# A change to a kernel

A Trainium2 kernel in raw Bass. Each change is traced through the code before it is run; then its result is given, and at the end why.

## The inputs

From the reference program:

~~~python
D_MODEL = 1024
BATCH = 1
SEQ = 2048
DEPTH = 1
M_HEADS = 4
M_DH = D_MODEL // 8
M_W = M_HEADS * M_DH
M_CHUNK = 64
CONV_K = 4
F_HEADS = 8
F_DH = D_MODEL // 16
F_W = F_HEADS * F_DH
Q_BLOCK = 128
D_MIX = M_W + F_W
EPS = 1e-6
SPLITS = (M_W, M_W, M_W, M_W, M_W, M_HEADS, M_HEADS,
          F_W, F_W, F_W, F_W, F_HEADS)
SPLIT_IDX = [int(s) for s in np.cumsum(SPLITS)[:-1]]
D_IN = int(sum(SPLITS))
kernel_name = "hymba_mlstm_fox_adaln_layer"
_drawn_inputs = setup_inputs
def setup_inputs(seed: int = 0) -> dict:
    key = jax.random.key(seed)
    ks = jax.random.split(key, 16)
    f32 = jnp.float32
    x = jax.random.normal(ks[0], (BATCH, SEQ, D_MODEL), f32)
    c = jax.random.normal(ks[1], (BATCH, D_MODEL), f32)
    norm_g = 1.0 + 0.02 * jax.random.normal(ks[2], (DEPTH, D_MODEL), f32)
    w_ada = 0.5 * D_MODEL ** -0.5 * jax.random.normal(ks[3], (DEPTH, D_MODEL, 3 * D_MODEL), f32)
    b_ada = 0.02 * jax.random.normal(ks[4], (DEPTH, 3 * D_MODEL), f32)
    w_in = D_MODEL ** -0.5 * jax.random.normal(ks[5], (DEPTH, D_MODEL, D_IN), f32)
    conv_w = CONV_K ** -0.5 * jax.random.normal(ks[6], (DEPTH, CONV_K, 2 * M_W), f32)
    conv_b = 0.01 * jax.random.normal(ks[7], (DEPTH, 2 * M_W), f32)
    b_igate = 0.1 * jax.random.normal(ks[8], (DEPTH, M_HEADS), f32)
    b_fgate_m = (jnp.linspace(3.0, 6.0, M_HEADS, dtype=f32)[None, :]
                 + 0.1 * jax.random.normal(ks[9], (DEPTH, M_HEADS), f32))
    mlstm_norm_g = 1.0 + 0.02 * jax.random.normal(ks[10], (DEPTH, M_W), f32)
    b_fgate_f = (jnp.linspace(1.0, 5.0, F_HEADS, dtype=f32)[None, :]
                 + 0.1 * jax.random.normal(ks[11], (DEPTH, F_HEADS), f32))
    fox_qnorm_g = 1.0 + 0.02 * jax.random.normal(ks[12], (DEPTH, F_DH), f32)
    fox_knorm_g = 1.0 + 0.02 * jax.random.normal(ks[13], (DEPTH, F_DH), f32)
    w_out = D_MIX ** -0.5 * jax.random.normal(ks[14], (DEPTH, D_MIX, D_MODEL), f32)
    return {"x": x, "c": c, "norm_g": norm_g, "w_ada": w_ada, "b_ada": b_ada,
            "w_in": w_in, "conv_w": conv_w, "conv_b": conv_b, "b_igate": b_igate,
            "b_fgate_m": b_fgate_m, "mlstm_norm_g": mlstm_norm_g, "b_fgate_f": b_fgate_f,
            "fox_qnorm_g": fox_qnorm_g, "fox_knorm_g": fox_knorm_g, "w_out": w_out}
def setup_inputs(seed=0):
    import zlib
    import numpy as np
    out = dict(_drawn_inputs(seed))
    spreads = {}
    factors = {'norm_g': 6.396,
     'b_ada': 2.937,
     'conv_b': 64.0,
     'b_igate': 64.0,
     'mlstm_norm_g': 29.023,
     'fox_qnorm_g': 8.0,
     'fox_knorm_g': 8.0}
    for name, (base, spread) in spreads.items():
        noise = np.random.default_rng([zlib.crc32(name.encode()), seed]).standard_normal(out[name].shape)
        drawn = base * np.exp(spread * noise) if base else spread * noise
        out[name] = __import__('jax').numpy.asarray(drawn.astype(out[name].dtype))
    for name, factor in factors.items():
        out[name] = (out[name] * factor).astype(out[name].dtype)
    return out
~~~

## The kernel

This version passes the check below. Parts that the changes do not touch are left out, as marked.

~~~python
import math
from contextlib import ExitStack
import concourse.bass as bass
from concourse import mybir
F32 = mybir.dt.float32
F32R = mybir.dt.float32r
ALU = mybir.AluOpType
ACT = mybir.ActivationFunctionType
AX_X = mybir.AxisListType.X
P = 128
D_MODEL = 1024
SEQ = 2048
EPS = 1e-6
KT = D_MODEL // P
TT = SEQ // P
NB = 512
TB = SEQ // NB
M_HEADS, M_DH = 4, 128
F_HEADS, F_DH = 8, 64
M_W, F_W = M_HEADS * M_DH, F_HEADS * F_DH
CONV_K = 4
M_GATES = 5 * M_W
F_Q = M_GATES + 2 * M_HEADS
F_GATES = F_Q + 4 * F_W
D_IN = F_GATES + F_HEADS
# ... lines 26 to 29 left out
ADA_ROWS = (CONV_K + 1) * 2 * M_HEADS + 2 + M_HEADS
# ... lines 31 to 33 left out
A_FV, A_MV, A_MO, A_MQ, A_MK, A_MZ, A_FZ = (i * M_HEADS for i in range(7))
COL_G, COL_WS, COL_EM = range(3)
NORM_GAIN = (CONV_K + 1) * 2 * M_HEADS + 2
# ... lines 37 to 40 left out
ROW_I, ROW_F, ROW_FF = 0, 32, 64
ROW_LOW = 16
GATE_ROWS = ROW_FF + ROW_LOW + F_HEADS
def modulate_and_project(nc, block, a, scratch, keep, fox):
    with ExitStack() as ctx:
# ... lines 46 to 48 left out
            return ctx.enter_context(nc.semaphore("a_" + name))
        params, qk_gain = keep["params"], keep["qk_gain"]
        w_land, w_hi, w_lo = keep["w_in_land"], keep["w_in_hi"], keep["w_in_lo"]
        h_hi = sb("h_hi", [P, KT, SEQ], F32R)
        with nc.sbuf_tensor("a_ada_rows", [P, KT, SEQ], F32) as ada_land:
            pass
        h_lo = sb("h_lo", [P, KT, SEQ], F32R)
        ident = keep["ident"]
        head_mean = sb("head_mean", [P, P], F32R)
        par_rows = keep["modulated"][0:PARAM_ROWS, 0, 0:P]
        gate_bias = sb("gate_bias", [GATE_ROWS, 1])
        wg_land = keep["modulated"][:, 1, 0:KT * (2 * M_HEADS + F_HEADS)].rearrange("p (k n) -> p k n", k=KT)
        w_view = a["w_in"][0].rearrange("(k p) n -> p k n", p=P)
        param_landed = keep["param_landed"]
        with ExitStack() as late:
            def lsb(name, shape, dt=F32):
                return late.enter_context(nc.sbuf_tensor("a1_" + name, shape, dt))
            w_gates = lsb("w_gates", [P, KT, GATE_ROWS], F32R)
            u_copy, work, stage = keep["u_copy"], keep["work"], keep["stage"]
            ps_u = late.enter_context(nc.psum_tensor("a1_ps_u", [P, 2, TB, NB], F32))
            RING = 4
            PIECES = ((0, 2), (2, 4), (4, 6), (6, 7), (7, 8))
            PAIRS_OF_TILES = TT // 2
            ring = [u_copy[:, 0], u_copy[:, 1], work[:, :], stage[:, 1]]
            ON_ACT = 2
            ada_rows = [ada_land[:, k, :] for k in range(KT)]
            ada_sum = stage[:, 0, :]
            x_pairs = [slot.rearrange("p (t d) -> p t d", t=2) for slot in ring]
            G_PAIRS = NB // P // 2
            c_rows = keep["modulated"][0:KT, 0, P:2 * P]
            c_cols = lsb("c_cols", [P, KT])
            one = lsb("one", [P, 1])
            scale = lsb("scale", [P, KT])
            gain = lsb("gain", [P, KT])
            shift = lsb("shift", [P, KT])
            sumsq = lsb("sumsq", [P, TT])
            rms = lsb("rms", [P, TT])
            rstd = lsb("rstd", [P, TT])
            squares = keep["squares"]
            unused = [squares[:, :, :], h_hi[:, KT - 2:, SEQ - NB:]]
            modulated = keep["modulated"]
            gate_sum = modulated[:, :, :].rearrange("p i n -> p (i n)")
            ps_h = [ps_u[:, 1, i, :] for i in range(2)]
# ... lines 92 to 98 stand in the diff
            wg_landed = sem("wg_landed")
            piece_landed = [sem(f"piece_landed{i}") for i in range(3)] + ada_landed
            ada_added = sem("ada_added")
            mod_psum = sem("mod_psum")
            x_scaled_act = sem("x_scaled_act")
            zeroed = sem("zeroed")
            eps_ready = sem("eps_ready")
            ident_ready = sem("ident_ready")
# ... lines 107 to 117 left out
            xt_psum = sem("xt_psum")
            h_hi_ready = sem("h_hi_ready")
            modulated_ready = sem("modulated_ready")
            split_done = sem("split_done")
            gates_psum = sem("gates_psum")
            gates_taken = sem("gates_taken")
# ... lines 124 to 127 left out
            HC = M_HEADS * CHUNKS
            assert F_HEADS * CHUNKS == P and CHUNK == P
# ... lines 130 to 133 left out
            neg_before = lsb("neg_before", [P, 1])
            m_col = lsb("m_col", [HC, 1])
            m_ends = lsb("m_ends", [M_HEADS, 2, CHUNKS])
            f_ends = lsb("f_ends", [F_HEADS, CHUNKS])
            m_next = lsb("m_next", [M_HEADS, CHUNKS + 1])
            f_next = lsb("f_next", [F_HEADS, CHUNKS + 1])
            decay = lsb("decay", [M_HEADS, CHUNKS])
            to_turn = pre_low[0:HC]
            hi_ready = sem("w_hi_ready")
            w_split = sem("w_split")
            wg_split = sem("wg_split")
            u_psum = sem("u_psum")
# ... lines 146 to 171 left out
            G = M_HEADS
            LOADS = ((2, 3 * G - 2, F_Q + 2 * P), (3 * G, 2 * G, 2 * M_W), (5 * G, 2 * G, 0), (7 * G, G, 4 * M_W),
                     (8 * G, G, F_Q + 3 * F_W))
# ... lines 175 to 177 left out
            PARTS = [slice(0, (TB - 1) * NB), slice((TB - 1) * NB, SEQ)]
            fox["after"] = {"u_psum": u_psum, "half_free": half_free, "stored": stored, "w_split": w_split,
# ... lines 180 to 182 left out
            def _(sp):
                ada_view = a["w_ada"][0].rearrange("(k p) n -> p k n", p=P)
                def load_piece(q):
                    first, end = PIECES[q]
                    sp.dma_start(ada_land[:, first:end, :], ada_view[:, first:end, 0:2 * D_MODEL]
                                 ).then_inc(piece_landed[q], 16)
                def load_x(i):
                    sp.dma_start(x_pairs[i % RING], a["x"][0, i * 2 * P:(i + 1) * 2 * P, :].rearrange("(t p) d -> p t d", p=P)
                                 ).then_inc(ring_landed[i % RING], 16)
# ... lines 192 to 211 stand in the diff
                for first, count, column in LOADS:
                    if first == TURN + G:
                        sp.wait_ge(stored, (TURN + 1) * 16)
                        load_ada(0)
                        load_ada(1)
                        for i in range(count):
                            if 2 <= i + 1 < KT:
                                sp.wait_ge(gate_added, i)
                                load_ada(i + 1)
                            sp.wait_ge(w_split, first + i - 1)
                            load_w(i % 2, column + i * P)
                        continue
                    with sp.Fori(0, count // 2) as n:
                        for par in range(2):
                            sp.wait_ge(w_split, n * 2 + par + first - 1)
                            load_w(par, (n * 2 + par) * P + column)
# ... lines 228 to 234 left out
                sp.wait_ge(w_split, END)
                for c in range(2):
                    load_fox_neg_f(sp, scratch, fox, 0, c)
                sp.wait_ge(u_psum, END)
# ... lines 239 to 244 left out
            def _(pool):
# ... lines 246 to 255 left out
                for h in range(HEADS_IN_TILE):
                    part = slice(h * F_DH, (h + 1) * F_DH)
                    pool.dma_start(par_rows[40:41, part], a["fox_qnorm_g"][:, :]).then_inc(param_landed, 16)
                    pool.dma_start(par_rows[41:42, part], a["fox_knorm_g"][:, :]).then_inc(param_landed, 16)
                pool.dma_start(par_rows[42:46, :],
                               a["mlstm_norm_g"].rearrange("b (j p) -> (b j) p", p=P)).then_inc(param_landed, 16)
                for i, row in enumerate((a["b_ada"][0:1, D_MODEL:2 * D_MODEL], a["b_ada"][0:1, 0:D_MODEL], a["norm_g"])):
                    pool.dma_start(par_rows[ADA_ROWS + i * KT:ADA_ROWS + (i + 1) * KT, :],
                                   row.rearrange("b (j p) -> (b j) p", p=P)).then_inc(param_landed, 16)
                for row, heads, name in ((ROW_I, M_HEADS, "b_igate"), (ROW_F, M_HEADS, "b_fgate_m"),
                                         (ROW_FF, F_HEADS, "b_fgate_f")):
                    pool.dma_start(gate_bias[row:row + heads, :], a[name].rearrange("b h -> h b")).then_inc(param_landed, 16)
                pool.affine_select(out=keep["mask"][:, :], in_=keep["mask"][:, :], compare_op=ALU.is_ge, fill=MASKED, base=0,
                                   pattern=[[-1, P]], channel_multiplier=1).then_inc(mask_ready, 1)
                for h in range(HEADS_IN_TILE):
                    part = slice(h * F_DH, (h + 1) * F_DH)
                    pool.wait_ge(ident_ready, h + 1)
                    pool.memset(head_mean[part, part].bitcast(F32), 1.0 / F_DH).then_inc(ident_ready, 1)
                pool.wait_ge(ident_ready, 1 + HEADS_IN_TILE)
                pool.wait_ge(finished, 1 + 2)
                pool.dma_start(scratch["gate_rows"], stage[0:GATE_ROWS, 0, :]).then_inc(stored, 16)
# ... lines 277 to 279 left out
                with pool.Fori(0, (TURN - NORM)) as n:
                    store(scratch["qkT"][:, bass.ds(n * P, P), :].rearrange("s p c -> p s c"), n + NORM, stage[:, :, :])
                def store_array(j):
                    store(scratch["arrays"][(j - TURN) * P:(j - TURN + 1) * P, :], j, stage[:, 0, :])
# ... lines 284 to 294 left out
                for kind, row, heads in ((FF, ROW_FF, F_HEADS), (F, ROW_F, M_HEADS), (I, ROW_I, M_HEADS)):
                    for buf, first in ((pre, row), (pre_low, row + ROW_LOW)):
                        pool.dma_start(buf[0:heads * CHUNKS, kind, :], scratch["gate_rows"][first:first + heads, :].rearrange(
# ... lines 298 to 331 left out
                with pool.Fori(2 * G, END - TURN - 1) as n:
                    store(scratch["arrays"][bass.ds(n * P, P), :], n + TURN, stage[:, 0, :])
                def store_last_tile():
                    for i, cols in enumerate(PARTS):
                        store(scratch["arrays"][(END - TURN - 1) * P:(END - TURN) * P, cols], END - 1 + i, stage[:, 0, cols])
                fox["store_last_tile"] = store_last_tile
            @block.vector
            def _(dve):
                dve.sem_inc(finished, 2)
                def split_w(par, n, j):
                    if n is not None:
                        dve.wait_ge(w_landed[par], n * 16)
                    dve.tensor_copy(w_hi[:, par], w_land[:, par]).then_inc(hi_ready, 1)
                    dve.wait_ge(hi_ready, j + 1)
                    dve.tensor_sub(w_lo[:, par], w_land[:, par], w_hi[:, par].bitcast(F32)).then_inc(w_split, 1)
                dve.memset(keep["eps"][:, :], EPS).then_inc(eps_ready, 1)
                dve.memset(w_gates[:, :, :].bitcast(F32), 0.0).then_inc(wg_split, 1)
# ... lines 349 to 353 left out
                def normalize(i):
                    inverse(i)
                    dve.wait_ge(rstd_ready, i + 1)
                    for t in range(2):
                        dve.tensor_scalar(x_pairs[i % RING][:, t], x_pairs[i % RING][:, t], rstd[:, 2 * i + t:2 * i + t + 1], None,
                                          ALU.mult).then_inc(x_scaled, 1)
                def split_h(b, k):
                    at = b * KT + k
                    cols = slice(b * NB, (b + 1) * NB)
                    dve.wait_ge(modulated_ready, at + 1)
                    dve.tensor_copy(h_hi[:, k, cols], modulated[:, k % 2]).then_inc(h_hi_ready, 1)
                    dve.wait_ge(h_hi_ready, at + 1)
                    dve.tensor_sub(h_lo[:, k, cols], modulated[:, k % 2], h_hi[:, k, cols].bitcast(F32)
                                   ).then_inc(split_done, 1)
# ... lines 368 to 370 left out
                inverse(1)
                dve.wait_ge(c_ready, 1)
                for q, (first, end) in enumerate(PIECES):
                    dve.wait_ge(piece_landed[q], 16)
                    for k in range(first, end):
                        if k == 0:
                            dve.tensor_scalar(ada_sum, ada_rows[k], c_cols[:, k:k + 1], None, ALU.mult).then_inc(ada_added, 1)
                        else:
# ... lines 379 to 394 stand in the diff
                inverse(3)
                dve.wait_ge(mod_psum, 1)
                dve.tensor_add(scale[:, :], ps_mod[:, 0:KT], params[:, ADA_ROWS:ADA_ROWS + KT]).then_inc(scale_ready, 1)
                dve.tensor_add(shift[:, :], ps_mod[:, KT:2 * KT], params[:, ADA_ROWS + KT:ADA_ROWS + 2 * KT]
                               ).then_inc(mod_ready, 1)
                dve.wait_ge(scale_ready, 1)
# ... lines 401 to 409 stand in the diff
                        split_w(1, 1, 1)
                dve.wait_ge(gates_taken, TB)
                dve.sem_inc(half_free, 1)
                dve.sem_inc(u_psum, 1)
                def begin(par, n, j, split=True):
                    dve.wait_ge(u_psum, j + 2)
                    if split:
                        split_w(par, n + 2, j + 2)
                def flat(par):
                    return ps_u[:, par].rearrange("p b n -> p (b n)")
                dve.wait_ge(gain_ready, 1)
                with dve.Fori(0, (TURN - NORM) // 2) as n:
                    for par in range(2):
# ... lines 423 to 425 left out
                        for b in range(TB):
                            cols = slice(b * NB, (b + 1) * NB)
                            dve.wait_ge(means_psum, j * TB + b)
                            dve.tensor_copy(squares[:, 0], work[:, cols]).then_inc(squares_hi, 1)
                            dve.wait_ge(squares_hi, j * TB + b + 1)
                            dve.tensor_sub(squares[:, 1], work[:, cols], squares[:, 0].bitcast(F32)).then_inc(squares_split, 1)
# ... lines 432 to 437 left out
                        dve.tensor_copy(stage[:, 0, :].bitcast(F32R), u_copy[:, par, :]).then_inc(stage_hi, 1)
                        dve.wait_ge(stage_hi, j + 1)
                        dve.tensor_sub(stage[:, 1, :].bitcast(F32R), u_copy[:, par, :],
                                       stage[:, 0, :]).then_inc(finished, 1)
                def turned(par, n, j):
# ... lines 443 to 445 left out
                    dve.tensor_copy(stage[:, 0, :], flat(par)).then_inc(finished, 1)
# ... lines 447 to 449 left out
                    if 0 <= k < KT:
                        dve.wait_ge(ada_landed[k % 2], (k // 2 + 2) * 16)
                        piece = stage[:, 1, k % 2 * D_MODEL:(k % 2 + 1) * D_MODEL]
# ... lines 453 to 476 left out
                def gate_carries():
# ... lines 478 to 480 left out
                    dve.tensor_tensor_scan(out=f_next[:, 1:], data0=ones[0:F_HEADS, 0:CHUNKS], data1=f_ends[:, :],
# ... lines 482 to 512 left out
                for kind, factor in ((0, 1.0), (1, float(M_DH) ** -0.5)):
                    with dve.Fori(0, G // 2) as n:
                        for par in range(2):
# ... lines 516 to 529 left out
                            dve.scalar_tensor_tensor(out=stage[:, 0, :], in0=work[:, :], scalar=factor,
                                                     in1=stage[:, 1, :], op0=ALU.mult, op1=ALU.mult).then_inc(finished, 1)
                def silu(par, n, j, split):
# ... lines 533 to 535 left out
                    dve.tensor_mul(stage[:, 0, :], flat(par), work[:, :]).then_inc(finished, 1)
# ... lines 537 to 542 left out
                def last_silu(i):
                    cols = PARTS[i]
# ... lines 545 to 547 left out
                    dve.tensor_mul(stage[:, 0, cols], flat(1)[:, cols], work[:, cols]).then_inc(finished, 1)
                fox["last_silu"] = last_silu
            @block.tensor
            def _(pe):
                def project(par, j, hi, lo, post=(), blocks=range(TB), between={}):
                    for k in range(KT):
# ... lines 554 to 556 left out
                        for b in blocks:
                            cols = slice(b * NB, (b + 1) * NB)
                            passes += [(b, hi, h_hi, cols), (b, hi, h_lo, cols)]
                        for b in blocks:
                            passes.append((b, lo, h_hi, slice(b * NB, (b + 1) * NB)))
                        for i, (b, w, h, cols) in enumerate(passes):
                            ins = pe.matmul(ps_u[:, par, b, :], w[:, k, :], h[:, k, cols], start=(k == 0 and i < 2 * len(blocks) and h is h_hi),
                                            stop=(k == KT - 1 and w is lo))
                            for first, last, step in post:
                                if first <= k <= last:
                                    slots = (last - first + 1) * len(passes)
                                    at = (k - first) * len(passes) + i
                                    step(1 - par, j - 1, range(at * TT // slots, (at + 1) * TT // slots))
                    ins.then_inc(u_psum, 1)
                def tile(par, j, post=()):
                    pe.wait_ge(w_split, j + 1)
                    pe.wait_ge(half_free, j + 1)
                    project(par, j, w_hi[:, par], w_lo[:, par], post)
                def head_means(par, j, tokens):
                    for t in tokens:
                        b, part = divmod(t, TT // TB)
                        if part < 2:
                            if part == 0:
                                pe.wait_ge(squares_split, j * TB + b + 1)
                            ins = pe.matmul(ps_u[:, par, b, :], head_mean[:, :], squares[:, part], start=(part == 0), stop=(part == 1))
                            if part == 1:
                                ins.then_inc(means_psum, 1)
                def turn(par, source, tokens):
                    view = ps_u[:, par].rearrange("p b (t n) -> p (b t) n", n=P)
# ... lines 586 to 599 left out
                def turn_x(b, k):
                    at = b * KT + k
                    if k == 0:
                        ready = x_scaled_act if b < ON_ACT else x_scaled
                        pe.wait_ge(ready, (b + 1 if b < ON_ACT else b + 1 - ON_ACT) * G_PAIRS * 2)
                    if b:
                        pe.wait_ge(modulated_ready, at - 1)
                    elif k >= len(ps_first):
                        pe.wait_ge(modulated_ready, k - len(ps_first) + 1)
                    for t in range(2 * G_PAIRS):
                        i = b * G_PAIRS + t // 2
# ... lines 611 to 640 stand in the diff
                pe.wait_ge(zeroed, 5)
                pe.wait_ge(ada_added, KT)
                for col in range(2 * KT):
# ... lines 644 to 657 stand in the diff
                    tile(0, n * 2 + 2, ((2, 5, head_means),))
                with pe.Fori(0, (CONV - TURN) // 2) as n:
                    tile(1, n * 2 + 1 + TURN, ((2, 4, turned),))
                    tile(0, n * 2 + 2 + TURN, ((2, 4, turned),))
                with pe.Fori(0, (END - CONV) // 2 - 1) as n:
                    tile(1, n * 2 + 1 + CONV)
                    tile(0, n * 2 + 2 + CONV)
                pe.wait_ge(w_split, END)
                pe.wait_ge(half_free, END)
                def last_tile(between):
                    project(1, END - 1, w_hi[:, 1], w_lo[:, 1], (), range(TB - 1), between)
                    project(1, END - 1, w_hi[:, 1], w_lo[:, 1], (), range(TB - 1, TB))
                fox["last_tile"] = last_tile
            @block.scalar
            def _(act):
                def copy(par, j, func=ACT.Copy):
                    act.wait_ge(u_psum, j + 2)
                    act.wait_ge(finished, j + 2)
                    return act.activation(u_copy[:, par, :], flat(par), func)
                def flat(par):
                    return ps_u[:, par].rearrange("p b n -> p (b n)")
                act.preload_act_table(ACT.Sqrt)
                act.wait_ge(eps_ready, 1)
                def root_mean_square(i):
                    act.wait_ge(ring_landed[i % RING], (i // RING + 1) * 16)
                    for t in range(2):
                        act.activation(unused[t], x_pairs[i % RING][:, t].rearrange("p (s n) -> p s n", s=2), ACT.Square,
                                       accum_out=sumsq[:, 2 * i + t:2 * i + t + 1]).then_inc(sumsq_ready, 1)
                    act.wait_ge(sumsq_ready, 2 * i + 2)
                    act.activation(rms[:, 2 * i:2 * i + 2], sumsq[:, 2 * i:2 * i + 2], ACT.Sqrt, bias=keep["eps"][:, 0:1],
                                   scale=1.0 / D_MODEL).then_inc(rms_ready, 1)
                def modulate(b, k):
                    at = b * KT + k
                    act.wait_ge(xt_psum, at + 1)
                    if at >= 2:
                        act.wait_ge(split_done, at - 1)
                    act.activation(modulated[:, k % 2], turned_x(b, k), ACT.Identity, bias=shift[:, k:k + 1],
# ... lines 695 to 719 stand in the diff
                act.sem_inc(finished, 1)
                act.preload_act_table_set("natural_log_exp_and_others")
                act.wait_ge(half_free, 2)
                act.activation(qk_gain[:, 0:G], params[:, 40:41].broadcast_to([P, G]), ACT.Copy,
                               scale=float(F_DH) ** -0.5)
                act.activation(qk_gain[:, G:2 * G], params[:, 41:42].broadcast_to([P, G]), ACT.Copy).then_inc(gain_ready, 1)
                with act.Fori(0, (TURN - NORM) // 2) as n:
                    for par in range(2):
# ... lines 728 to 731 left out
                        act.wait_ge(means_psum, (j + 1) * TB)
# ... lines 733 to 756 left out
                with act.Fori(0, G) as n:
                    for par in range(2):
# ... lines 759 to 761 left out
                        act.activation(work[:, :], flat(par), ACT.Identity,
# ... lines 763 to 765 left out
                        act.activation(stage[:, 1, :], work[:, :], ACT.Sigmoid).then_inc(sigmoid_ready, 1)
                def sigmoid(par, j, i, cols):
                    act.wait_ge(u_psum, j + 2 + i)
                    act.wait_ge(finished, j + 3)
                    act.activation(work[:, cols], flat(par)[:, cols], ACT.Sigmoid).then_inc(sigmoid_ready, 1)
                with act.Fori(0, (END - SILU) // 2 - 1) as n:
                    for par in range(2):
                        sigmoid(par, n * 2 + par + SILU, 0, slice(0, SEQ))
                sigmoid(0, END - 2, 0, slice(0, SEQ))
# ... lines 775 to 780 left out
def load_fox_k(sp, scratch, fox, pair, c):
    rows = slice(F_W + pair * P, F_W + (pair + 1) * P)
# ... lines 783 to 788 left out
def load_fox_v(sp, scratch, fox, half, pair):
    cols = slice(half * SEQ // 2, (half + 1) * SEQ // 2)
    sp.dma_start(fox["v_tok"][:, :, :, :].rearrange("p t h d -> p (t h d)")[:, cols],
                 scratch["arrays"][(A_FV + pair) * P:(A_FV + pair + 1) * P, cols]).then_inc(fox["v_landed"][half], 16)
def fox_z(fox, pair, J):
    return fox["first_z"] if (pair, J) == (0, 0) else fox["gate_z"][:, J * NB:(J + 1) * NB]
def load_fox_z(sp, scratch, fox, pair, J):
    cols = slice(J * NB, (J + 1) * NB)
    sp.dma_start(fox_z(fox, pair, J), scratch["arrays"][(A_FZ + pair) * P:(A_FZ + pair + 1) * P, cols]
                 ).then_inc(fox["z_landed"][J == TB - 1], 16)
def forgetting_heads(nc, block, a, scratch, keep, fox, w_land):
    with ExitStack() as ctx:
# ... lines 801 to 806 left out
        QT = NB // P
        GROUPS = TT // QT
        HP = HEADS_IN_TILE
        PAIRS = F_HEADS // HP
# ... lines 811 to 817 left out
        IN_W = W_LAND // BLOCK2
        REST = (HP * QT - IN_W) * BLOCK2
        after = fox["after"]
        probs_tail = keep["u_copy"]
        tail = probs_tail[:, :, :].rearrange("p h t -> p (h t)")
        FIRST_HEAD = P * QT * (QT + 1) // 2
# ... lines 824 to 826 left out
        stage_1 = keep["stage"][:, 1]
        probs_t = [sb("probs_t", [P, HP, NB])[:, :, :], heads(keep["work"][:, HP * NB:2 * HP * NB])]
        inv_wide = stage_1[:, 3 * NB:4 * NB].rearrange("p (r h d) -> p r h d", r=QT, h=HP)
        y_out = keep["stage"][:, 0, 0:2 * NB].rearrange("p (i c) -> p i c", i=2)
# ... lines 831 to 859 left out
        def probs(n, J, h, r, cols):
            if J == 3 and r == 0:
                return probs_tail[:, h, cols]
            if (n, J) == (0, 0):
                first = h * FIRST_HEAD + P * r * (r + 1) // 2
                return tail[:, first + cols.start:first + cols.stop]
            region = (n + (J == 2)) % 2
            width = (J + 1) * NB
            row = {0: h * QT + r, 1: h * QT + r, 2: h * QT + r, 3: (r - 2) * HP + h if r > 1 else h}[J]
            in_rest = J == 0 or (J == 2 and row >= IN_W) or (J == 3 and r == 1)
            first = (row - IN_W if J == 2 and in_rest else row) * width
            return (rests if in_rest else mains)[region][:, first + cols.start:first + cols.stop]
# ... lines 872 to 876 left out
        CHUNKS_OF = [(n, J, r, c, NB if c < J else (r + 1) * P, c == J)
                     for n in range(PAIRS) for J in range(GROUPS) for r in range(QT) for c in range(J + 1)]
        PER_PAIR = len(STEPS) // PAIRS
        LAST_CHUNK = [m for m, chunk in enumerate(CHUNKS_OF) if chunk[-1]]
# ... lines 881 to 885 left out
        USE_OF = {use: u for u, use in enumerate(USES)}
# ... lines 887 to 902 left out
        for n in range(1, PAIRS):
            at = (n - 1) * PER_PAIR
            POINTS += [(at + 24, n * PER_PAIR), (at + 36, n * PER_PAIR + 12), (at + 38, n * PER_PAIR + 12),
                       (at + 58.5, (n + 1) * PER_PAIR)]
        def produced(s):
            if s >= POINTS[-1][0]:
                return POINTS[-1][1]
            (s0, c0), (s1, c1) = next(pair for pair in zip(POINTS, POINTS[1:]) if pair[0][0] <= s < pair[1][0])
# ... lines 911 to 913 left out
        ROWS = [(m, (n, J, r, h, c * NB + width)) for m, (n, J, r, c, width, last) in enumerate(CHUNKS_OF) if last
                for h in range(HP)]
        first_rows = HP * QT
        EXPS, at = [], first_rows
        for s in range(len(STEPS)):
            following = STEPS[s + 1][:2] if s + 1 < len(STEPS) and STEPS[s + 1][2] == 0 else None
            here = []
            while at < len(ROWS):
                m, row = ROWS[at]
                ready = m < produced(s - 1) and len(here) < 2 and sum(x[-1] for x in here) + row[-1] <= WIDEST
                if not (ready or (following is not None and row[:2] == following)):
                    break
                here.append(row)
                at += 1
            EXPS.append(here)
        assert at == len(ROWS) and produced(-1) == QT
# ... lines 930 to 932 left out
        def _(sp):
            first_loads, load_late, load_carry, load_again, memory_rest = memory["sync"](sp)
            sp.wait_ge(after["u_psum"], U_TILES + 2)
# ... lines 936 to 997 left out
        def _(pool):
            pool.wait_ge(fox["mask_ready"], 1)
            for n in range(PAIRS):
                for J in range(GROUPS):
                    pool.wait_ge(landed[J], (n + 1) * FOX_LANDED)
                    for r in range(QT):
                        at = group_index(n, J) * QT + r
                        if (n, J, r) == (0, 1, QT - 1):
                            fox["store_last_tile"]()
                        if at >= QT:
                            pool.wait_ge(s_used, HP * (LAST_CHUNK[at - QT] + 1))
# ... lines 1009 to 1019 left out
        def _(pe):
            def scores(m):
                n, J, r, c, width, last = CHUNKS_OF[m]
# ... lines 1023 to 1026 left out
                rows = slice(r * P, (r + 1) * P)
                banks = [ps_s[:, m % SLOTS, h, :] for h in range(HP)]
                for q, k in ((HI, HI), (LO, HI), (HI, LO)):
                    for h in range(HP):
                        own = slice(h * F_DH, (h + 1) * F_DH)
# ... lines 1032 to 1035 left out
            def turn(n, J, kt):
                for h in range(HP):
# ... lines 1038 to 1041 left out
                    for r in range(columns_of(J, kt) // P, QT):
                        ins = pe.transpose(ps_t[:, u % T_BANKS, r * P:(r + 1) * P],
                                           probs(n, J, h, r, slice(kt * P, (kt + 1) * P)), ident[:, :])
# ... lines 1045 to 1053 left out
            def product(s, n, J, kt):
# ... lines 1055 to 1063 left out
                first = columns_of(J, kt)
                for h in range(HP):
                    ins = pe.matmul(ps_o[h * F_DH:(h + 1) * F_DH, first:], v_tok[:, kt, h, :],
                                    probs_t[s % 2][:, h, first:], start=(kt == 0), stop=(kt == key_tiles(J) - 1))
# ... lines 1068 to 1077 left out
            for s, step in enumerate(STEPS):
# ... lines 1079 to 1091 left out
        def _(dve):
            def logits(m):
                n, J, r, c, width, last = CHUNKS_OF[m]
                keys = slice(c * NB, c * NB + width)
                bias = diagonal(n, J, r) if last else neg_f[c]
                if last:
# ... lines 1098 to 1105 left out
                if last:
# ... lines 1107 to 1110 left out
            def copies(s):
                n, J, kt = STEPS[s]
                for h in range(HP):
                    u = USE_OF["probs", n, J, kt, h]
                    if on_vector(USES[u]):
                        first = columns_of(J, kt)
# ... lines 1117 to 1119 left out
                        dve.tensor_copy(probs_t[s % 2][:, h, first:], ps_t[:, u % T_BANKS, first:]
# ... lines 1121 to 1127 left out
            def gate(n, J):
# ... lines 1129 to 1132 left out
                else:
                    dve.wait_ge(z_landed[J == TB - 1], (n + 1) * (16 if J == TB - 1 else 3 * 16))
# ... lines 1135 to 1150 left out
            for s, (n, J, kt) in enumerate(STEPS):
# ... lines 1152 to 1165 left out
        def _(act):
            act.preload_act_table_set("natural_log_exp_and_others")
            memory_early, memory_rest = memory["scalar"](act)
            def exponential(n, J, r, h, width):
                act.wait_ge(max_ready, rows_before(n, J) + r * HP + h + 1)
                row = probs(n, J, h, r, slice(0, width))
                act.activation(row, row, ACT.Exp, bias=neg_max[:, J, h, r:r + 1],
                               accum_out=row_sum[:, J, r, h:h + 1]).then_inc(exp_ready, 1)
            def copies(s):
                n, J, kt = STEPS[s]
                for h in range(HP):
                    u = USE_OF["probs", n, J, kt, h]
                    if not on_vector(USES[u]):
                        first = columns_of(J, kt)
# ... lines 1180 to 1182 left out
                        act.activation(probs_t[s % 2][:, h, first:], ps_t[:, u % T_BANKS, first:], ACT.Copy
                                       ).then_inc(copied_by_act, 1)
            for m in range(produced(-1)):
                n, J, r, c, width, last = CHUNKS_OF[m]
                if last:
# ... lines 1188 to 1194 left out
            for s in range(len(STEPS)):
                due = s + 1 < len(STEPS) and STEPS[s + 1][2] == 0
                if due:
                    for row in EXPS[s]:
                        exponential(*row)
                if s + 1 < len(STEPS):
                    copies(s + 1)
                if not due:
                    for row in EXPS[s]:
                        exponential(*row)
# ... lines 1205 to 1207 left out
def memory_buffers(nc):
    H, W = M_HEADS, M_DH + 1
    with ExitStack() as ctx:
# ... lines 1211 to 1214 left out
        mem = {"w_hi": sb("w_hi", [P, KT, D_MODEL], F32R),
# ... lines 1216 to 1234 left out
        mem["w_lo"] = sb("w_lo", [P, KT, D_MODEL], F32R)
# ... lines 1236 to 1243 left out
def memory_heads_and_output(nc, ctx, a, scratch, keep, w_land, out, mem):
    def sem(name):
        return ctx.enter_context(nc.semaphore("m_" + name))
    H, W = M_HEADS, M_DH + 1
# ... lines 1248 to 1250 left out
    (w_hi, w_lo, y, ones, future, decay, m_prev, o_in, gate, v_in, state, scores, to_turn, den, stats, moments, rstd, result,
     gated, normed, z_in, g_max, w_in, diff, q_w, k_w, x_in, update) = (mem[name] for name in (
         "w_hi", "w_lo", "y", "ones", "future", "decay", "m_prev", "o_in", "gate", "v_in", "state", "scores", "to_turn", "den",
# ... lines 1254 to 1258 left out
    def at(i):
        return slice(i * W, (i + 1) * W)
    numerators = ps_m[:, 0:2, 0:2 * W].rearrange("p b (h w) -> p b h w", w=W)
    num = [ps_m[:, h // 2, at(h % 2)] for h in range(H)]
    new = [ps_m[:, 0, at(2)], ps_m[:, 1, at(2)], ps_m[:, 2, at(0)], ps_m[:, 2, at(1)]]
# ... lines 1264 to 1313 left out
    def sync_parts(sp):
        def tile_rows(first, c):
            return scratch["arrays"][first * P:(first + H) * P, bass.ds(c * CHUNK, CHUNK)].rearrange("(h p) t -> p h t", p=P)
# ... lines 1317 to 1326 left out
        def load_x(par, c):
            sp.dma_start(x_in[:, par, :], a["x"][0, bass.ds(c * CHUNK, CHUNK), :]).then_inc(x_landed[par], 16)
# ... lines 1329 to 1352 left out
        def main(fox_stored):
            load_late(1, 1)
            for par in range(2):
                load_x(par, par)
            for y_stored, count in fox_stored:
                sp.wait_ge(y_stored, count)
            reload_late(0, 2)
            with sp.Fori(0, CHUNKS // 2 - 2) as n:
                for par in range(2):
                    reload(1 - par, n * 2 + par + 3)
                    store(par, n * 2 + par)
                    load_x(par, n * 2 + par + 2)
# ... lines 1365 to 1369 left out
            for b in range(ON):
                cols = slice(b * NB, (b + 1) * NB)
                sp.wait_ge(last_added, b + 1)
                sp.dma_start(out[0, SEQ - CHUNK:, cols], result[:, 1, cols]).then_inc(last_stored, 16)
# ... lines 1374 to 1402 left out
    def tensor_parts(pe):
# ... lines 1404 to 1428 left out
        def products(par, c):
# ... lines 1430 to 1496 left out
    def vector_parts(dve):
        def low_weights(ks):
            for k in ks:
                dve.wait_ge(w_hi_ready, k + 1)
                dve.tensor_sub(w_lo[:, k, :], w_land[:, k, :], w_hi[:, k, :].bitcast(F32)).then_inc(w_ready, 1)
# ... lines 1502 to 1620 left out
        def main():
# ... lines 1622 to 1633 left out
            for b in range(ON):
                cols = slice(b * NB, (b + 1) * NB)
                dve.wait_ge(projected, CHUNKS + b)
                dve.tensor_mul(update[:, 1, cols], ps_out[:, b, :], gate[:, cols]).then_inc(out_taken, 1)
                dve.wait_ge(out_taken, 1 + CHUNKS + b)
                dve.tensor_add(result[:, 1, cols], update[:, 1, cols], x_in[:, 1, cols]).then_inc(last_added, 1)
        return early, main
    def scalar_parts(act):
        def high_weights(ks):
            for k in ks:
                act.activation(w_hi[:, k, :], w_land[:, k, :], ACT.Copy).then_inc(w_hi_ready, 1)
# ... lines 1645 to 1674 left out
        def main(w_landed, fox_stored):
            act.wait_ge(w_landed, 16)
            high_weights(range(6))
            for y_stored, count in fox_stored:
                act.wait_ge(y_stored, count)
# ... lines 1680 to 1694 left out
def layer(nc, a, out):
# ... lines 1696 to 1713 left out
    with ExitStack() as ctx:
        keep = {
            "params": ctx.enter_context(nc.sbuf_tensor("params", [P, PARAM_ROWS], F32)),
            "gate_cols": ctx.enter_context(nc.sbuf_tensor("gate_cols", [P, 3, M_HEADS, CHUNKS], F32)),
            "eps": ctx.enter_context(nc.sbuf_tensor("eps", [P, 1], F32)),
            "qk_gain": ctx.enter_context(nc.sbuf_tensor("qk_gain", [P, 2 * M_HEADS], F32)),
        }
        for name in ("param_landed", "stored"):
            keep[name] = ctx.enter_context(nc.semaphore(name))
        keep["w_in_land"] = ctx.enter_context(nc.sbuf_tensor("w_in_land", [P, 2, KT, P], F32))
        for name in ("w_in_hi", "w_in_lo"):
            keep[name] = ctx.enter_context(nc.sbuf_tensor(name, [P, 2, KT, P], F32R))
        fox = {"landed": [ctx.enter_context(nc.semaphore(f"fox_landed{i}")) for i in range(TB)]}
        keep["ident"] = ctx.enter_context(nc.sbuf_tensor("ident", [P, P], F32))
        mem = memory_buffers(nc)
        with ExitStack() as outer:
# ... lines 1730 to 1738 left out
            keep["modulated"] = osb("modulated", [P, 2, NB])
# ... lines 1740 to 1748 left out
            w_land = outer.enter_context(nc.sbuf_tensor("w_land", [P, KT, D_MODEL], F32))
# ... lines 1750 to 1772 left out
~~~

## The check

Each version is built for the chip and then run in the instruction-level simulator with its race detector on. The run must end, and the outputs must be finite and agree with the reference within bounds. A version can fail by a data race, a semaphore race, a deadlock, NaN or inf, wrong values, a read of memory that it has not written, or a refusal by the build. The simulator fills memory that was never written with NaN and refuses most reads of bytes that still belong to an earlier tile.

## Change 1, to the kernel above

~~~diff
--- before.py
+++ after.py
@@ -92,7 +92,8 @@
             ps_first = ps_h + [ps_u[:, 0, b, :] for b in range(1, TB)]
             def turned_x(b, k):
                 return ps_h[k % 2] if b else ps_first[k % len(ps_first)]
-            ps_mod, ps_gates = ps_u[:, 1, 2, :], ps_u[:, 1, 3, :]
+            ps_mod = ps_u[:, 1, 2, :]
+            ps_gates = [ps_u[:, 1, 3 - i, :] for i in range(2)]
             c_landed = sem("c_landed")
             ring_landed = [sem(f"ring_landed{i}") for i in range(RING)]
             ada_landed = [sem(f"ada_landed{i}") for i in range(2)]
@@ -192,20 +193,19 @@
                 def load_w(par, column):
                     sp.dma_start(w_land[:, par], w_view[:, :, bass.ds(column, P)]).then_inc(w_landed[par], 16)
                 sp.dma_start(c_rows[:, :], a["c"].rearrange("b (k p) -> (b k) p", p=P)).then_inc(c_landed, 16)
-                for i in range(PAIRS_OF_TILES):
-                    if i >= RING:
-                        sp.wait_ge(xt_psum, ((i - RING) // G_PAIRS + 1) * KT)
+                load_x(0)
+                load_x(1)
+                for q in range(len(PIECES)):
+                    load_piece(q)
+                load_x(2)
+                load_w(0, F_Q)
+                load_x(3)
+                sp.dma_start(wg_land[:, :, 0:2 * M_HEADS], w_view[:, :, M_GATES:F_Q]).then_inc(wg_landed, 16)
+                sp.dma_start(wg_land[:, :, 2 * M_HEADS:], w_view[:, :, F_GATES:D_IN]).then_inc(wg_landed, 16)
+                load_w(1, F_Q + P)
+                for i in range(RING, PAIRS_OF_TILES):
+                    sp.wait_ge(xt_psum, ((i - RING) // G_PAIRS + 1) * KT)
                     load_x(i)
-                    if i == 1:
-                        load_piece(0)
-                        load_piece(1)
-                        sp.dma_start(wg_land[:, :, 0:2 * M_HEADS], w_view[:, :, M_GATES:F_Q]).then_inc(wg_landed, 16)
-                        sp.dma_start(wg_land[:, :, 2 * M_HEADS:], w_view[:, :, F_GATES:D_IN]).then_inc(wg_landed, 16)
-                        load_w(0, F_Q)
-                        for q in range(2, len(PIECES)):
-                            load_piece(q)
-                    if i == 3:
-                        load_w(1, F_Q + P)
                 def load_ada(k):
                     sp.dma_start(stage[:, 1, k % 2 * D_MODEL:(k % 2 + 1) * D_MODEL],
                                  a["w_ada"][0, k * P:(k + 1) * P, 2 * D_MODEL:]).then_inc(ada_landed[k % 2], 16)
@@ -379,16 +379,6 @@
                             dve.wait_ge(ada_added, k)
                             dve.scalar_tensor_tensor(out=ada_sum, in0=ada_rows[k], scalar=c_cols[:, k:k + 1], in1=ada_sum,
                                                      op0=ALU.mult, op1=ALU.add).then_inc(ada_added, 1)
-                dve.wait_ge(wg_split, 1)
-                dve.wait_ge(wg_landed, 2 * 16)
-                for n, (row, first, count) in enumerate(((ROW_I, 0, M_HEADS), (ROW_F, M_HEADS, M_HEADS),
-                                                         (ROW_FF, 2 * M_HEADS, F_HEADS))):
-                    part = wg_land[:, :, first:first + count]
-                    hi = w_gates[:, :, row:row + count]
-                    dve.tensor_copy(hi, part).then_inc(wg_split, 1)
-                    dve.wait_ge(wg_split, 2 + 2 * n)
-                    dve.tensor_sub(w_gates[:, :, row + ROW_LOW:row + ROW_LOW + count], part, hi.bitcast(F32)
-                                   ).then_inc(wg_split, 1)
                 split_w(0, 1, 0)
                 dve.wait_ge(half_free, 1)
                 inverse(2)
@@ -401,9 +391,22 @@
                 dve.scalar_tensor_tensor(out=gain[:, :], in0=scale[:, :], scalar=1.0,
                                          in1=params[:, ADA_ROWS + 2 * KT:ADA_ROWS + 3 * KT],
                                          op0=ALU.add, op1=ALU.mult).then_inc(mod_ready, 1)
+                def split_gates():
+                    dve.wait_ge(wg_split, 1)
+                    dve.wait_ge(wg_landed, 2 * 16)
+                    for n, (row, first, count) in enumerate(((ROW_I, 0, M_HEADS), (ROW_F, M_HEADS, M_HEADS),
+                                                             (ROW_FF, 2 * M_HEADS, F_HEADS))):
+                        part = wg_land[:, :, first:first + count]
+                        hi = w_gates[:, :, row:row + count]
+                        dve.tensor_copy(hi, part).then_inc(wg_split, 1)
+                        dve.wait_ge(wg_split, 2 + 2 * n)
+                        dve.tensor_sub(w_gates[:, :, row + ROW_LOW:row + ROW_LOW + count], part, hi.bitcast(F32)
+                                       ).then_inc(wg_split, 1)
                 for b in range(TB):
                     for k in range(KT):
                         split_h(b, k)
+                        if (b, k) == (0, 0):
+                            split_gates()
                         if 0 < b < TB - 1 and k in (2, 5):
                             normalize((b + 1) * G_PAIRS + (k == 5))
                     if b == 1:
@@ -611,30 +614,30 @@
                         ins = pe.transpose(turned_x(b, k)[:, t * P:(t + 1) * P], x_pairs[i % RING][:, t % 2, k * P:(k + 1) * P],
                                            ident[:, :])
                     ins.then_inc(xt_psum, 1)
-                def first_products(b):
+                def first_products(at):
+                    b, k = divmod(at, KT)
                     cols = slice(b * NB, (b + 1) * NB)
-                    pe.wait_ge(split_done, (b + 1) * KT)
-                    pe.wait_ge(w_split, 1)
-                    for k in range(KT):
-                        for w, h in ((w_hi, h_hi), (w_hi, h_lo), (w_lo, h_hi)):
-                            last = k == KT - 1 and w is w_lo
-                            ins = pe.matmul(ps_u[:, 0, b, :], w[:, 0, k, :], h[:, k, cols],
-                                            start=(k == 0 and w is w_hi and h is h_hi), stop=last)
-                            if last and b == TB - 1:
-                                ins.then_inc(u_psum, 1)
-                            yield
-                    if b:
-                        pe.wait_ge(gates_taken, b)
-                    else:
+                    pe.wait_ge(split_done, at + 1)
+                    if at == 0:
+                        pe.wait_ge(w_split, 1)
+                    for w, h in ((w_hi, h_hi), (w_hi, h_lo), (w_lo, h_hi)):
+                        ins = pe.matmul(ps_u[:, 0, b, :], w[:, 0, k, :], h[:, k, cols],
+                                        start=(k == 0 and w is w_hi and h is h_hi), stop=(k == KT - 1 and w is w_lo))
+                    if at == TB * KT - 1:
+                        ins.then_inc(u_psum, 1)
+                def gate_products(at):
+                    b, k = divmod(at, KT)
+                    cols = slice(b * NB, (b + 1) * NB)
+                    if at == 0:
                         pe.wait_ge(wg_split, 7)
-                    for k in range(KT):
-                        for h in (h_hi, h_lo):
-                            ins = pe.matmul(ps_gates[0:GATE_ROWS], w_gates[:, k, :], h[:, k, cols],
-                                            start=(k == 0 and h is h_hi), stop=(k == KT - 1 and h is h_lo))
-                            if k == KT - 1 and h is h_lo:
-                                ins.then_inc(gates_psum, 1)
-                            yield
-                PER_TURN = 5 * KT // KT
+                    if k == 0 and b > 1:
+                        pe.wait_ge(gates_taken, b - 1)
+                    for i, h in enumerate((h_hi, h_lo)):
+                        ins = pe.matmul(ps_gates[b % 2][0:GATE_ROWS], w_gates[:, k, :], h[:, k, cols],
+                                        start=(k == 0 and i == 0), stop=(k == KT - 1 and i == 1))
+                    if k == KT - 1:
+                        ins.then_inc(gates_psum, 1)
+                LAG = 4
                 ahead = len(ps_first)
                 for k in range(ahead):
                     turn_x(0, k)
@@ -644,14 +647,14 @@
                     first = (D_MODEL + col * P) % (2 * D_MODEL)
                     ins = pe.matmul(ps_mod[:, col:col + 1], ada_sum[:, first:first + P], one[:, :], start=True, stop=True)
                 ins.then_inc(mod_psum, 1)
-                for b in range(TB + 1):
-                    products = first_products(b - 1) if b else iter(())
-                    for k in range(KT):
-                        if b < TB and (b or k >= ahead):
-                            turn_x(b, k)
-                        for _ in range(PER_TURN):
-                            next(products, None)
-                    next(products, None)
+                done = 0
+                for at in range(ahead, TB * KT + LAG):
+                    if at < TB * KT:
+                        turn_x(*divmod(at, KT))
+                    while done <= at - LAG:
+                        first_products(done)
+                        gate_products(done)
+                        done += 1
                 pe.wait_ge(ident_ready, 1 + HEADS_IN_TILE)
                 with pe.Fori(0, (TURN - NORM) // 2) as n:
                     tile(1, n * 2 + 1, ((2, 5, head_means),))
@@ -695,25 +698,28 @@
                                    scale=gain[:, k:k + 1]).then_inc(modulated_ready, 1)
                 def take_gates(b):
                     act.wait_ge(gates_psum, b + 1)
-                    act.activation(stage[0:GATE_ROWS, 0, b * NB:(b + 1) * NB], ps_gates[0:GATE_ROWS], ACT.Identity,
+                    act.activation(stage[0:GATE_ROWS, 0, b * NB:(b + 1) * NB], ps_gates[b % 2][0:GATE_ROWS], ACT.Identity,
                                    bias=gate_bias[:, 0:1]).then_inc(gates_taken, 1)
-                def scale_x(i):
+                def scale_x(i, parts=range(2)):
                     act.wait_ge(rstd_ready, i + 1)
-                    for t in range(2):
+                    for t in parts:
                         x = x_pairs[i % RING][:, t]
                         act.activation(x, x, ACT.Copy, scale=rstd[:, 2 * i + t:2 * i + t + 1]).then_inc(x_scaled_act, 1)
                 for i in range(ON_ACT * G_PAIRS):
                     root_mean_square(i)
-                    if i % 2:
-                        scale_x(i - 1)
-                        scale_x(i)
+                    if i == 1:
+                        scale_x(0)
+                        scale_x(1)
+                scale_x(2)
                 act.wait_ge(mod_ready, 2)
                 for b in range(TB):
                     for k in range(KT):
                         modulate(b, k)
+                        if b == 0 and k in (1, 3):
+                            scale_x(3, [k // 2])
                         if 0 < b < TB - 1 and k in (1, 4):
                             root_mean_square((b + 1) * G_PAIRS + (k == 4))
-                        if b and k == 7:
+                        if b and k == 5:
                             take_gates(b - 1)
                 take_gates(TB - 1)
                 act.wait_ge(gates_taken, TB)
~~~

### Trace

1. The diff, in order.
 - Names: `ps_gates` changes from bank `ps_u[:, 1, 3]` to the list of banks (1,3) and (1,2). `ps_mod` stays in bank (1,2).
 - Sync queue: x pairs 0 and 1, then pieces 0 to 4, x 2, `load_w(0)`, x 3, the two `wg_land` loads, `load_w(1)`, then x 4 to 7 behind `xt_psum`. Semaphores: `ring_landed`, `piece_landed`, `w_landed`, `wg_landed`.
 - Vector: the gate-weight split leaves the place before `split_w(0, 1, 0)`. It becomes `split_gates()`, called after `split_h(0, 0)`. It touches `wg_land`, `w_gates`, `wg_split`.
 - Tensor: the generator becomes `first_products(at)` and `gate_products(at)`, run with `LAG = 4`. Semaphores: `split_done`, `w_split`, `wg_split`, `gates_taken`, `gates_psum`, `u_psum`.
 - Scalar: `take_gates` picks bank `b % 2` and moves to k == 5. `scale_x(3)` is cut into halves after `modulate(0, 1)` and `modulate(0, 3)`.

2. Bank (1,2) now holds both `ps_mod` and the odd gate blocks. Can gate product 8 overwrite the modulation sums before the Vector engine reads them? The adds for `scale` and `shift` read `ps_mod`. `gain` waits `scale_ready` and is the second increment of `mod_ready`, the shift add being the first. The Scalar engine waits `mod_ready` 2 before `modulate(0, 0)`. Product 8 needs `split_done` 9, hence `modulated_ready` 9. Both reads therefore precede it, and this closes.

3. Reuse of the gate banks. b = 0 uses (1,3), b = 1 uses (1,2), b = 2 uses (1,3) after `gates_taken` 1, and b = 3 uses (1,2) after `gates_taken` 2. The Scalar engine reads the matching bank by `b % 2`. Each group issues its start matmul at k == 0 and owns its bank while open. The Trainium skill's PSUM page says a first matmul clears bits over its own bank and written quadrants, so the interleaved projection group in (0,b) and the transposes in (1,0) and (1,1) do not disturb it.

4. Transpose banks. `ps_first` is (1,0), (1,1), (0,1), (0,2), (0,3), so `ahead` is 5. Product 8 opens bank (0,1), last used by the transposes of (0, 7). `split_done` 9 implies that `modulate(0, 7)` has read it. Banks (0,2) and (0,3) were last read by `modulate(0, 3)` and `modulate(0, 4)`. These close.

5. Can the tensor queue deadlock? At at = 5, `turn_x(0, 5)` needs `modulated_ready` 1, then products 0 and 1 need `split_done` 1 and 2. Their transposes are already issued. At at = 8, `turn_x(1, 0)` needs `x_scaled_act` 8: pairs 0, 1, 2 give 6, and the halves of pair 3 give 7 after `modulate(0, 1)` and 8 after `modulate(0, 3)`. The latter needs only `xt_psum` 4 and `split_done` 2. At at = 11 product 7 increments `gates_psum` to 1, and the Scalar engine takes it after `modulate(1, 5)`, at 13. Product 16, in trip 20, needs `gates_taken` 1. Product 24, in trip 28, needs 2, taken after `modulate(2, 5)`, at 21. The last trip, at = 35, does product 31. No cycle is found.

6. Loads and rings. Pairs 4 and 5 wait `xt_psum` 8, pairs 6 and 7 wait 16, as the slot reuse needs. `root_mean_square(4)` follows `modulate(1, 1)`, whose transpose does not need pair 4. The Vector engine's `normalize(4)` follows `split_h(1, 2)`. This closes. `wg_landed` is waited at 32, the sum of both DMAs.

7. `u_psum`: the matmul of at == 31 increments it once, before the last `gates_psum` increment. The Vector engine's own increment follows `gates_taken` 4. The order is kept, since the Trainium skill's TensorE page has matmuls complete in program order.

8. Where do the moved gate weights live? The unchanged line is `wg_land = keep["modulated"][:, 1, 0:KT * (2 * M_HEADS + F_HEADS)]`. With KT = 8 and 16 columns, that is `modulated[:, 1, 0:128]`. `modulate(b, k)` writes `modulated[:, k % 2]`, 512 columns. So `modulate(0, 1)` writes all the bytes of `wg_land`.

9. Is that write held until `split_gates()` has read? `modulate(0, 1)` has at = 1: it does `act.wait_ge(xt_psum, at + 1)`, that is 2, and `if at >= 2` skips the `split_done` wait. Transposes 0 and 1 were issued long before, among the five ahead. The only other gate is `act.wait_ge(mod_ready, 2)`, passed before `modulate(0, 0)`. In the old order the Vector engine finished its gate copies and subtractions ahead of the `mod_ready` increments on the same queue; that was the protection.

10. Now the Vector queue does `mod_ready` to 2, then `split_h(0, 0)` with waits on `modulated_ready` 1 and `h_hi_ready` 1, then `split_gates()` with three copies and three subtractions reading `wg_land`. After `modulate(0, 0)` the Scalar engine proceeds directly to `modulate(0, 1)`. No semaphore goes from any of the six reads to that write. `scale_x(3, [0])` comes after `modulate(0, 1)`, so it does not delay it.

11. Could `wg_split` help? It is waited by the Vector engine itself and by `gate_products(0)`, at 7, on the tensor queue. `modulate(0, 1)` depends on transposes issued before that product, so nothing reaches it.

12. The DMA side has the same hole. `wg_landed` 32 is now waited only inside `split_gates()`, after `mod_ready`. The load into `modulated[:, 1, 0:128]` is therefore also unordered against the Scalar write. Formerly the wait preceded `mod_ready`.

13. Could wrong values or a stale read be reported instead? In timing, `modulate(0, 1)` follows `modulate(0, 0)` immediately, while the Vector engine still has a copy and a subtraction before the gate reads. The gate weights would probably be overwritten with modulated x, giving finite wrong gates. The race detector sees the unordered pair at that access, well before outputs are compared.

14. Weighing: the bank sharing, lag schedule and semaphore counts hold. The fault is `modulated[:, 1, 0:128]`, read by `split_gates()` and written by `modulate(0, 1)` with no ordering, plus the DMA write to the same bytes. It is missing on every schedule. The forecast is a data race in SBUF.

Verdict before the run: it fails with a data race (chance of passing: 3 in 100).

### Result

The version failed with a data race.

~~~text
RaceCondition: Single-core race (core 0)
WRITE(modulated) without proper synchronization with prior op WRITE(modulated) that updates a_wg_landed to 16, but this WRITE only waited on a_wg_landed >= 0. The prior op is SDMA packets on HWDGE queue of SP (qSPDynamicHW) engines 0,1,2,3,4,5,6,7,8,9,10,11,12,13,14,15 (#11 on engine 0).
Prior Instruction I-63 :  SP DMACopy out=[dt.float32@modulated_set+512:[[1024, 128], [16, 8], [1, 8]]] in=[dt.float32@in_w_in_set+2560:[[4624, 128], [591872, 8], [1, 8]]] queue=qSPDynamicHW mode=Copy oob_is_err=True cce_op=AluOpType.bypass single_packet=False ant_dge_precooked=True  update:S[a_wg_landed]+=16
Current Instruction I-2269 : ACT Activation wait:S[a_xt_psum]>=2 out=[dt.float32@modulated_set+512:[[1024, 128], [1, 512]]] in=[dt.float32@a1_ps_u_set+2560:[[4096, 128], [1, 512]], dt.float32@a1_shift_set+1:[[8, 128], [1, 1]], dt.float32@a1_gain_set+1:[[8, 128], [1, 1]], 0] func=ActivationFunctionType.Identity  update:S[a_modulated_ready]++1
~~~

## Trying a fix

Steps 8 to 12 found this fault: `modulate(0, 1)`, I-2269, writes `modulated[:, 1]` at +512 after waiting only `xt_psum` 2, while I-63 is a load into `wg_land` counted by `a_wg_landed`. The repair must hold that write until all six reads are done, which is `wg_split` 7.

~~~diff
--- before.py
+++ after.py
@@ -693,4 +693,6 @@
                     at = b * KT + k
                     act.wait_ge(xt_psum, at + 1)
+                    if at == 1:
+                        act.wait_ge(wg_split, 7)
                     if at >= 2:
                         act.wait_ge(split_done, at - 1)
~~~

`wg_split` reaches 7 by the memset, three copies and three subtractions, all behind `wg_landed` 32, so one wait orders both the reads and the two loads. `split_gates()` needs only `modulated_ready` 1, given by `modulate(0, 0)`, and loads issued before any sync wait, so no cycle appears. Later writes of that half follow in order. The remaining risk is a second fault in the new lag schedule or in left-out uses of bank (0,0); the counts printed support a pass. Chance of passing: 87 in 100.

The patched version passed the check.

The run confirms that `wg_split` 7 closes both the load against the Scalar write and the six reads against it, in the simulator; the patched version was not run on a chip. One phrase of the try is wrong: the memset of `w_gates` raises `wg_split` before the Vector engine waits on `wg_landed`, so only the three copies and three subtractions are behind `wg_landed` 32. A count of 7 needs all six of them, so the wait still orders the reads and both loads. The patch cures the fault and keeps every part of the change. It gives up an overlap: `modulate(0, 1)` can no longer run beside `split_gates()`. Calling `split_gates()` before the `gain` instruction would also order the pair, but it would take back part of the move, since the split would again stand ahead of the second `mod_ready` increment.

## Why change 1 failed

The deciding rule is that a write must be ordered after the earlier DMA write, and after the reads, of the same bytes; the message applies it to the DMA write, and the missing path is in the code. Before the change the wait on `wg_landed` and the gate-weight instructions stood ahead of both `mod_ready` increments on the Vector queue, so `act.wait_ge(mod_ready, 2)` covered them.

A chip is exposed too. The Trainium skill's DMA page says that only the full completion count shows that the data landed, and its overview page says that engines synchronize only through semaphores. The activation can overwrite gate weights not yet read, or a late DMA can overwrite modulated x.

The trace in hindsight. The forecast of a data race in SBUF was right. Steps 8 to 10 decided it, and step 12 names the exact pair reported. The trace ranked the read-against-write pair first, and the message does not report that one. In the patched version one wait orders both. Recounted: 128 columns, `x_scaled_act` 6 + 2 = 8, `wg_split` 1 + 6 = 7, product 16 in trip 20, product 31 in trip 35. The patched version keeps the shared gate banks and `LAG = 4`, so its pass bears out the conclusions of steps 2 to 7 in the simulator. Step 13's likely outcome, overwritten gate weights giving finite wrong gates, is a guess about timing.

To carry over. When a wait and the reads behind it move later on an engine's queue, check which semaphore increments they used to precede, and whether another engine relied on those increments before writing an alias of the same buffer.
